# A change to a kernel

A Trainium2 kernel in Tile. Each change is traced through the code before it is run; then its result is given, and at the end why.

## The inputs

From the reference program:

~~~python
D_MODEL = 1024
BATCH = 1
SEQ = 256
DEPTH = 1
N_MIXERS = 4
NORM_EPS = 1e-6
GLA_HEADS = 4
GLA_DK = D_MODEL // 2
GLA_DV = D_MODEL
GLA_RANK = 16
GLA_TAU = 16.0
GLA_CHUNK = 64
GLA_IN = 2 * GLA_DK + 2 * GLA_DV + GLA_RANK
RWKV_HEAD = 64
RWKV_HEADS = D_MODEL // RWKV_HEAD
RWKV_DECAY_RANK = 64
RWKV_A_RANK = 64
RWKV_GATE_RANK = 128
RWKV_GN_EPS = 64e-5
RWKV_SHIFT_MIXES = 6
SB_HEADS = 16
SB_HEAD_DIM = D_MODEL // SB_HEADS
SB_BLOCK = 128
ML_HEADS = 4
ML_DK = D_MODEL // 2
ML_DV = D_MODEL
ML_CHUNK = 64
ML_IN = 2 * ML_DK + 2 * ML_DV + 2 * ML_HEADS
FFN_DIM = 2816
CONV_WIDTH = 3
ATT_HEADS = 8
ATT_HEAD_DIM = 128
KV_LATENT = 256
IDX_HEADS = 8
IDX_DIM = 64
TOPK_MAX = 256
Q_BLOCK = 128
ATT_SCALE = ATT_HEAD_DIM ** -0.5
INDEX_SCALE = (IDX_HEADS ** -0.5) * (IDX_DIM ** -0.5)
DN_HEADS = 8
DN_DK = 128
DN_DV = 128
CONV_WIDTH_2 = 4
CHUNK = 64
N_GROUPS = 4
EXPERTS_PER_GROUP = 8
N_EXPERTS = N_GROUPS * EXPERTS_PER_GROUP
EXPERT_TOPK = 2
EXPERT_FF = 512
MOE_BLOCK = 128
def setup_inputs(seed=0):
    out = dict(first_inputs(seed))
    for name, value in second_inputs(seed + 1).items():
        if name != "x":
            out[name + "_2"] = value
    return out
def setup_inputs(seed=0):
    import zlib
    import numpy as np
    out = dict(_drawn_inputs(seed))
    spreads = {}
    factors = {'l0_gla_out_norm': 2.958,
     'l0_norm2': 2.858,
     'l0_ffn_conv_b': 2.822,
     'b_ada_2': 3.515,
     'kv_norm_g_2': 7.494,
     'dn_norm_g_2': 31.643}
    for name, (base, spread) in spreads.items():
        noise = np.random.default_rng([zlib.crc32(name.encode()), seed]).standard_normal(out[name].shape)
        drawn = base * np.exp(spread * noise) if base else spread * noise
        out[name] = jnp.asarray(drawn.astype(out[name].dtype))
    for name, factor in factors.items():
        out[name] = (out[name] * factor).astype(out[name].dtype)
    return out
~~~

## The kernel

This version passes the check below. Parts that the changes do not touch are left out, as marked.

~~~python
import itertools
from contextlib import ExitStack
import numpy as np
import concourse.bass as bass
import concourse.tile as tile
from concourse import mybir
F32 = mybir.dt.float32
F32R = mybir.dt.float32r
I32 = mybir.dt.int32
AF = mybir.ActivationFunctionType
ALU = mybir.AluOpType
AX = mybir.AxisListType.X
PSUM = bass.MemoryType.PSUM
DRAM = bass.MemoryType.DRAM
T, D = 256, 1024
FF = 2816
NE = 32
CAP = 64
NRAW, NHI, NLO = 6, 4, 4
N_WO, N_UP, DN_ADA = 5, 4, range(18)
BIG = 1e30
ALPHA = float(2.0 ** 0.25)
ATT_SCALE = 128.0 ** -0.5
IDX_SCALE = (8.0 ** -0.5) * (64.0 ** -0.5)
C_COLS = {}
# ... lines 26 to 28 left out
    same = (s // 64) == (t // 64)
# ... lines 30 to 44 left out
    for tb in range(2):
# ... lines 46 to 56 left out
CONST = constants()
N_KEEP = C_COLS["u16"][0]
V_SIZES = [("gcw", 66), ("ucw", 66), ("gcb", 22), ("ucb", 22), ("cvw", 96), ("c", 8), ("bada", 48), ("fn", 8), ("lg", 8),
           ("lb", 8)]
V_COLS = {}
# ... lines 62 to 65 left out
V_N = _o
R_NAMES = ["norm1", "out_norm", "norm2", "ln_g1", "ln_b1"]
R_N = len(R_NAMES) * 1024
S_SIZES = [("kvg", 256), ("dng", 128), ("alog", 8), ("dtb", 8)]
S_COLS = {}
# ... lines 71 to 74 left out
S_N = _o
def build(tc, I, out, dbg=None):
    nc = tc.nc
    with ExitStack() as ctx:
        _build(ctx, tc, nc, I, out, dbg or {})
def _build(ctx, tc, nc, I, out, dbg):
    pe, act, dve, pool = nc.tensor, nc.scalar, nc.vector, nc.gpsimd
    keep = ctx.enter_context(tc.tile_pool(name="keep", bufs=1))
    wp = ctx.enter_context(tc.tile_pool(name="wp", bufs=3))
    resp = ctx.enter_context(tc.tile_pool(name="resp", bufs=2))
    xsp = ctx.enter_context(tc.tile_pool(name="xsp", bufs=1))
    smp = ctx.enter_context(tc.tile_pool(name="smp", bufs=4))
    pm = ctx.enter_context(tc.tile_pool(name="pm", bufs=4, space=PSUM))
    ps = ctx.enter_context(tc.tile_pool(name="ps", bufs=4, space=PSUM))
    dp = ctx.enter_context(tc.tile_pool(name="dp", bufs=1, space=DRAM))
    def tap(name, ap):
        if name in dbg:
            nc.sync.dma_start(out=dbg[name], in_=ap)
    def bank(pool_=None, name="bank"):
        p = ps if pool_ is None else pool_
        return p.tile([128, 512], F32, tag="b", name=name)
    xres = resp.tile([128, 2, 1024], F32, tag="res", name="xres")
    cst = keep.tile([128, N_KEEP], F32, name="cst")
    rstk = ExitStack()
    rp = rstk.enter_context(tc.tile_pool(name="early", bufs=1, side="right", reuse_waits="tile"))
    cst2 = rp.tile([128, CONST.shape[1] - N_KEEP], F32, name="cst2")
    junks = ExitStack()
    junkp = junks.enter_context(tc.tile_pool(name="junkp", bufs=2, side="right", reuse_waits="tile"))
    adas = ExitStack()
    adap = adas.enter_context(tc.tile_pool(name="ada", bufs=1))
    gla = ExitStack()
    gp = gla.enter_context(tc.tile_pool(reuse_waits="tile", name="gla", bufs=1))
    def g4(shape, name):
        return gp.tile([128] + list(shape), F32, tag="g4", name=name, bufs=8)
# ... lines 109 to 113 left out
    mhalf = keep.tile([128, 32], F32, name="mhalf")
    pool.memset(mhalf, -0.5)
    vec = rp.tile([128, V_N], F32, name="vec")
    svec = rp.tile([128, S_N], F32, name="svec")
    def C(n):
        o, s = C_COLS[n]
        return cst[:, o:o + s] if o < N_KEEP else cst2[:, o - N_KEEP:o - N_KEEP + s]
    def V(n):
        o, s = V_COLS[n]
        return vec[:, o:o + s]
    def SV(n):
        o, s = S_COLS[n]
        return svec[:, o:o + s]
    ident = C("ident")
    def row(n, pl, eng=None, **kw):
        r = pl.tile([128, 1024], F32, name="row_" + n, **kw)
        i = R_NAMES.index(n)
        (eng or pool).dma_start(out=r, in_=I["rows"][i * 1024:(i + 1) * 1024].partition_broadcast(128))
        return r
    lo_last, hi_last = [None], [None]
    pins = []
    def wload(src, kn, cn):
        raw = wp.tile([128, kn, cn], F32, tag="raw", name="raw", bufs=NRAW)
        nc.sync.dma_start(out=raw, in_=src)
        lo = wp.tile([128, kn, cn], F32R, tag="lo", name="wlo", bufs=NLO)
        hi = wp.tile([128, kn, cn], F32R, tag="hi", name="whi", bufs=NHI)
        with ExitStack() as st:
            if pins:
                for i in pins.pop(0):
                    st.enter_context(tc.issue_after(i))
            hi_last[0] = act.activation(out=hi, in_=raw, func=AF.Copy).ins
            lo_last[0] = dve.tensor_tensor(out=lo, in0=raw, in1=hi.bitcast(F32), op=ALU.subtract).ins
        return hi, lo
    def kslice(w, k0, kn, c0, cn):
        return w[k0 * 128:(k0 + kn) * 128, c0:c0 + cn].rearrange("(k p) n -> p k n", p=128)
    mm_last = [None]
    def mm3(o, ah, al, bh, bl, start, stop, **kw):
        pe.matmul(o, lhsT=ah, rhs=bh, start=start, stop=False, **kw)
        pe.matmul(o, lhsT=ah, rhs=bl, start=False, stop=False, **kw)
        mm_last[0] = pe.matmul(o, lhsT=al, rhs=bh, start=False, stop=stop, **kw).ins
    def linB_(xs, w, c0, ncols, sink):
        xh, xl = xs
        for ct in range(-(-ncols // 256)):
# ... lines 157 to 167 left out
    def linA_(xs, w, K, c0, sink, head=1, tail=1, fine=1):
        xh, xl = xs
        KT = K // 128
        for ct in range(2):
            p = [bank(pm) for _ in range(2)]
            def part(tb, k0, kn, hi, lo, cs=slice(0, 512)):
                ts = slice(tb * 128, (tb + 1) * 128)
                for k in range(kn):
                    kk = k0 + k
                    mm3(p[tb][:, cs], xh[:, kk, ts], xl[:, kk, ts], hi[:, k, cs], lo[:, k, cs], kk == 0, kk == KT - 1, skip_group_check=fine > 1)
# ... lines 178 to 197 left out
    def turns(*gens):
        gens = list(gens)
        while gens:
            for g in list(gens):
                try:
                    next(g)
                    yield
                except StopIteration:
                    gens.remove(g)
    def run(*gens):
        for _ in turns(*gens):
            pass
    def linA(*a, **k):
        run(linA_(*a, **k))
    def linB(*a, **k):
        run(linB_(*a, **k))
    def xtile(slot, dt=F32, name="xt", shape=(8, 256)):
        return xsp.tile([128] + list(shape), dt, tag=f"x{slot}", name=name)
    def split_pair(h, l):
        return xtile(h, F32R, "xh"), xtile(l, F32R, "xl")
    def tsplit_block(src, tb, xs, scale=1.0):
        xh, xl = xs
        for kq in range(2):
# ... lines 221 to 232 left out
    def rsqrt(ms, eps, n):
        a = smp.tile([128, n], F32, tag="rs_a", name="rs_a")
        r = smp.tile([128, n], F32, tag="rs_r", name="rs_r")
        dve.tensor_scalar(out=a, in0=ms, scalar1=eps, scalar2=None, op0=ALU.add)
        pool.tensor_tensor(out=r, in0=a, in1=mhalf[:, :n], op=ALU.pow)
        return r
    def junk():
        return junkp.tile([128, 516], F32, tag="junk", name="junk")
    def rms_stat(src, n, scale):
        if n <= 512:
            ms = smp.tile([128, 1], F32, tag="ms", name="ms")
            act.activation(out=junk()[:, :n], in_=src, func=AF.Square, scale=scale, accum_out=ms)
            return rsqrt(ms, 1e-6, 1)
        m2 = smp.tile([128, 2], F32, tag="ms2", name="ms2")
        for i in range(2):
            half_stat(m2, i, src[:, i * 512:(i + 1) * 512])
        return half_rms(m2)
    def half_stat(m2, i, src):
        act.activation(out=junk()[:, :512], in_=src, func=AF.Square, scale=1 / 32.0, accum_out=m2[:, i:i + 1])
    def half_rms(m2):
        a = smp.tile([128, 1], F32, tag="rs_a1", name="rs_a1")
        r = smp.tile([128, 1], F32, tag="rs_r1", name="rs_r1")
        dve.scalar_tensor_tensor(out=a, in0=m2[:, 0:1], scalar=1e-6, in1=m2[:, 1:2], op0=ALU.add, op1=ALU.add)
        pow_last[0] = pool.tensor_tensor(out=r, in0=a, in1=mhalf[:, :1], op=ALU.pow).ins
        return r
    xs1 = split_pair(0, 1)
    def norm_split(src, g, tmp, tb, xs, r):
        for c in range(2):
            cs = slice(c * 512, (c + 1) * 512)
            dve.scalar_tensor_tensor(out=tmp[:, cs], in0=src[:, cs], scalar=r, in1=g[c], op0=ALU.mult, op1=ALU.mult)
        return tsplit_block(tmp, tb, xs)
    n1h = n1[:, 0:512], n1[:, 512:1024]
    va = gp.tile([128, 2, 1024], F32, name="va")
    def sink_v(ct, tb, p):
        act.activation(out=va[:, tb, ct * 512:(ct + 1) * 512], in_=p, func=AF.Copy)
    gv = linA_(xs1, I["l0_gla_w_in"], 1024, 1024, sink_v, head=2)
    r1 = rms_stat(xres[:, 0], 1024, 1 / 32.0), rms_stat(xres[:, 1], 1024, 1 / 32.0)
    for tb in range(2):
# ... lines 271 to 278 left out
    condT = adap.tile([128, 8], F32, name="condT")
    ada_acc = {}
    modT = adap.tile([128, 6, 8], F32, name="modT")
    def ada(m, kk):
        raw = wp.tile([128, 1024], F32, tag="raw", name="raw_a", bufs=NRAW)
        nc.sync.dma_start(out=raw, in_=I["w_ada_2"][0][kk * 128:(kk + 1) * 128, m * 1024:(m + 1) * 1024])
        if kk == 0:
            ada_acc[m] = adap.tile([128, 1024], F32, tag="ada", name="ada_acc")
        acc = ada_acc[m]
        with tc.issue_after(lo_last[0]):
# ... lines 289 to 291 left out
            else:
                dve.scalar_tensor_tensor(out=acc, in0=raw, scalar=cs, in1=acc, op0=ALU.mult, op1=ALU.add)
        if kk == 7:
            for jq in range(2):
                p = bank()
                pv = p.rearrange("p (j t) -> p j t", j=4)
                for j in range(4):
                    jj = jq * 4 + j
                    pe.transpose(pv[:, j], acc[:, jj * 128:(jj + 1) * 128], ident)
                jv = junk()[:, :512].rearrange("p (j t) -> p j t", j=4)
                for j in range(4):
# ... lines 303 to 306 left out
    def adas_():
        while ada_todo:
            ada(*ada_todo.pop(0))
            yield
    ada_gen = adas_()
    def ada_with(g):
        for _ in g:
            next(ada_gen, None)
            yield
    rowscr = dp.tile([9, 1024], F32, name="rowscr")
    ro = adap.tile([128, 9, 8], F32, name="ro")
    gbt = keep.tile([128, 2, 8], F32, name="gbt")
    sh1_, sc1_, gt1_, sh2_, sc2_, gt2_ = (modT[:, m] for m in range(6))
    def rows_out(n0, n):
        p = bank()
        pe.transpose(p[0:n * 8, 0:128], ro[:, n0:n0 + n].rearrange("p n j -> p (n j)"), ident)
        oT = adap.tile([n * 8, 128], F32, name=f"oT{n0}")
        dve.tensor_copy(out=oT, in_=p[0:n * 8, 0:128])
        pool.dma_start(out=rowscr[n0:n0 + n].rearrange("n (j c) -> (n j) c", j=8), in_=oT)
    def rows_a():
        dve.scalar_tensor_tensor(out=ro[:, 0], in0=sc1_, scalar=1.0, in1=V("fn"), op0=ALU.add, op1=ALU.mult)
        dve.tensor_scalar(out=ro[:, 1], in0=V("fn"), scalar1=ALPHA, scalar2=None, op0=ALU.mult)
        dve.tensor_copy(out=ro[:, 2], in_=sh1_)
        rows_out(0, 3)
    def rows_b():
        dve.tensor_scalar(out=ro[:, 3], in0=gt1_, scalar1=1.0, scalar2=None, op0=ALU.add)
        dve.tensor_scalar(out=ro[:, 4], in0=gt2_, scalar1=1.0, scalar2=None, op0=ALU.add)
        dve.scalar_tensor_tensor(out=ro[:, 5], in0=sc2_, scalar=1.0, in1=V("lg"), op0=ALU.add, op1=ALU.mult)
        dve.scalar_tensor_tensor(out=ro[:, 6], in0=sc2_, scalar=1.0, in1=V("lb"), op0=ALU.add, op1=ALU.mult)
        dve.tensor_tensor(out=ro[:, 6], in0=ro[:, 6], in1=sh2_, op=ALU.add)
        dve.tensor_scalar(out=ro[:, 7], in0=V("lg"), scalar1=ALPHA, scalar2=None, op0=ALU.mult)
        dve.tensor_scalar(out=ro[:, 8], in0=V("lb"), scalar1=ALPHA, scalar2=None, op0=ALU.mult)
        dve.tensor_copy(out=gbt, in_=ro[:, 5:7])
        rows_out(3, 6)
    def spread(src, n, ct):
        p = bank()
        for j in range(4):
            r = n * 8 + ct * 4 + j
            pe.matmul(p[:, j * 128:(j + 1) * 128], lhsT=ident[0:src.shape[0], r:r + 1].to_broadcast([src.shape[0], 128]), rhs=src, start=True, stop=True)
        return p
    def spread_to(out, src, n):
        for ct in range(2):
            act.activation(out=out[:, ct * 512:(ct + 1) * 512], in_=spread(src, n, ct), func=AF.Copy)
        return out
    def scrow(src, name, pl, **kw):
        r = pl.tile([128, 1024], F32, name=name, **kw)
        pool.dma_start(out=r, in_=src.partition_broadcast(128))
        return r
    with gla:
        w = I["l0_gla_w_in"]
        wup = gp.tile([17, 512], F32, name="wup")
        with tc.issue_after(pow_last[0]):
            pool.dma_start(out=wup, in_=I["wup"])
            onorm = row("out_norm", gp)
        al = gp.tile([32, 256], F32, name="al")
# ... lines 362 to 364 left out
        def sink_q(ct, p):
            act.activation(out=qT[:, ct * 2:ct * 2 + 2], in_=p, func=AF.Copy, scale=128.0 ** -0.5)
        def sink_k(ct, p):
            act.activation(out=kT[:, ct * 2:ct * 2 + 2], in_=p, func=AF.Copy)
        def sink_r(ct, tb, p):
            s = slice(ct * 512, (ct + 1) * 512)
            g = gp.tile([128, 512], F32, tag="gr", name="gr", bufs=2)
            act.activation(out=g, in_=p, func=AF.Silu)
            dve.tensor_tensor(out=og[tb][:, s], in0=og[tb][:, s], in1=g, op=ALU.mult)
        run(gv)
        with tc.issue_after(hi_last[0]):
            act.activation(out=condT, in_=V("c"), func=AF.Silu)
        linB(xs1, I["wal"], 0, 128, lambda ct, p: dve.tensor_copy(out=al[0:16], in_=p[0:16, 0]))
        la = g4([2, 512], "la")
        a = g4([2, 512], "la_a")
        pl = [bank() for _ in range(2)]
        for tb in range(2):
# ... lines 382 to 385 left out
        for tb in range(2):
# ... lines 387 to 415 left out
        for tb in range(2):
# ... lines 417 to 427 left out
        S = [None] * 4
        msq = [smp.tile([128, 4], F32, tag="gms", name="gms", bufs=2) for _ in range(2)]
        og = []
        for tb in range(2):
            og.append(g4([1024], "og"))
            for h in range(4):
# ... lines 434 to 437 left out
                for half in range(2):
# ... lines 439 to 443 left out
                    if n < 3:
                        sp = bank()[:, 0:256]
                        pe.matmul(sp, lhsT=ket[rs, tb, h], rhs=va[rs, tb, vs], start=True, stop=True)
                        sn = gp.tile([128, 256], F32, tag=f"S{h}", name=f"S{h}", bufs=2)
# ... lines 448 to 457 left out
        for tb in range(2):
            tsplit_block(og[tb], tb, xs2)
    x1 = resp.tile([128, 2, 1024], F32, tag="res", name="x1")
    def sink_res(xin, xout, m2, more=None):
        def f(ct, tb, p):
            s = slice(ct * 512, (ct + 1) * 512)
            dve.tensor_tensor(out=xout[:, tb, s], in0=p, in1=xin[:, tb, s], op=ALU.add)
            half_stat(m2[tb], ct, xout[:, tb, s])
            if more:
                more(tb, s)
        return f
    def ms2s():
        return [smp.tile([128, 2], F32, tag="ms2", name="ms2") for _ in range(2)]
# ... lines 471 to 475 left out
    scr = [[dp.tile([8 * 16512], F32, name=f"scr{i}{hg}") for hg in range(2)] for i in range(2)]
    xs3 = split_pair(0, 1)
    hst = ExitStack()
    hp_ = hst.enter_context(tc.tile_pool(reuse_waits="tile", name="hrow", bufs=1))
    with tc.tile_pool(reuse_waits="tile", name="ffn", bufs=2) as fp:
# ... lines 481 to 483 left out
        for tb in range(2):
            ia, iv = norm_split(x1[:, tb], n2h, fp.tile([128, 1024], F32, tag="xn", name="xn2"), tb, xs3, r2[tb])
# ... lines 486 to 492 left out
        hh = fp.tile([128, 22, 256], F32R, name="hh", bufs=1)
        hl = fp.tile([128, 22, 256], F32R, name="hl", bufs=1)
# ... lines 495 to 500 left out
        def conv(p, c, ch, cw, cb, o):
            wv = V(cw).rearrange("p (j c) -> p j c", j=3)
            act.activation(out=o, in_=p[:, c], func=AF.Identity, scale=wv[:, 2, ch:ch + 1], bias=V(cb)[:, ch:ch + 1])
            dve.scalar_tensor_tensor(out=o[:, 1:], in0=p[:, c, :255], scalar=wv[:, 1, ch:ch + 1], in1=o[:, 1:],
                                     op0=ALU.mult, op1=ALU.add)
            dve.scalar_tensor_tensor(out=o[:, 2:], in0=p[:, c, :254], scalar=wv[:, 0, ch:ch + 1], in1=o[:, 2:],
                                     op0=ALU.mult, op1=ALU.add)
        for i in range(11):
            gu = {}
            def sink(nm, cw, cb):
                def f(ct, p):
                    o = fp.tile([128, 2, 256], F32, tag=nm, name=nm)
                    for c in range(2):
                        conv(p, c, i * 2 + c, cw, cb, o[:, c])
                    gu[nm] = o
                return f
# ... lines 517 to 525 left out
        xp = resp.tile([128, 2, 1024], F32, tag="res", name="xp")
        h1 = [fp.tile([128, 1024], F32, tag="xn", name=f"h1{i}") for i in range(2)]
        m2xp = ms2s()
        def scaled(tb, s):
            dve.tensor_tensor(out=h1[tb][:, s], in0=xp[:, tb, s], in1=sc1[:, s], op=ALU.mult)
# ... lines 531 to 544 left out
        for tb in range(2):
# ... lines 546 to 553 left out
    def sink_z(ct, tb, p):
        zv = ytok[tb].rearrange("p (h t) -> p h t", h=8)[:, ct * 4:ct * 4 + 4]
        act.activation(out=zv, in_=h4(p), func=AF.Silu)
        pool.tensor_tensor(out=zv, in0=zv, in1=SV("dng")[:, None, :].to_broadcast([128, 4, 128]), op=ALU.mult)
# ... lines 558 to 562 left out
        for tb in range(2):
# ... lines 564 to 568 left out
    dst = dstk.enter_context(tc.tile_pool(reuse_waits="tile", name="second", bufs=1))
    dnk = ExitStack()
    dnp = dnk.enter_context(tc.tile_pool(reuse_waits="tile", name="dn", bufs=1))
    sbc = ExitStack()
    sb = sbc.enter_context(tc.tile_pool(reuse_waits="tile", name="idx", bufs=1))
    def q4(shape=(128, 4, 256), name="q4", bufs=1):
        return sb.tile(list(shape), F32, tag=name, name=name, bufs=bufs)
    cqk = [dst.tile([128, 8, 256], F32, tag="cq", name="cqk0")]
    ytok = [dnp.tile([128, 1024], F32, name=f"ytok{i}") for i in range(2)]
    bc4 = lambda ap: ap[:, :, None].to_broadcast([128, 4, 128])
    mg = resp.tile([128, 2, 1024], F32, tag="res", name="mg")
    g1_ = dst.tile([128, 2, 1024], F32, name="g1_")
    def sink_g(t):
        def f(ct, tb, p):
            act.activation(out=t[:, tb, ct * 512:(ct + 1) * 512], in_=p, func=AF.Tanh, scale=0.5)
        return f
    def sink_b(t, fin):
        def f(ct, tb, p):
            g = t[:, tb, ct * 512:(ct + 1) * 512]
            dve.scalar_tensor_tensor(out=g, in0=g, scalar=1.0, in1=p, op0=ALU.add, op1=ALU.mult)
            if fin:
                dve.tensor_tensor(out=g, in0=g, in1=g1_[:, tb, ct * 512:(ct + 1) * 512], op=ALU.add)
        return f
    kidx = sb.tile([128, 256], F32, name="kidx")
    smT = sb.tile([128, 256], F32, name="smT")
    def sink_sm(ct, p):
        act.activation(out=kidx[0:64], in_=p[0:64, 0], func=AF.Copy)
        act.activation(out=smT[64:96], in_=p[64:96, 0], func=AF.Copy)
    linB(xsh, I["wsm"], 0, 128, sink_sm)
    pool.dma_start(out=kidx[64:128], in_=kidx[0:64])
    smt = sb.tile([128, 2, 24], F32, name="smt")
    p = bank()
    for tb in range(2):
# ... lines 602 to 607 left out
        hi, lo = wload(kslice(w, k0, 4, 1024, 256), 4, 256)
        for tb in range(2):
# ... lines 610 to 613 left out
    for tb in range(2):
        r = rms_stat(pv[:, tb], 256, 1 / 16.0)
        dve.scalar_tensor_tensor(out=kv[:, tb], in0=pv[:, tb], scalar=r, in1=SV("kvg"), op0=ALU.mult, op1=ALU.mult)
    kvh = dst.tile([128, 2, 256], F32R, name="kvh")
    kvl = dst.tile([128, 2, 256], F32R, name="kvl")
# ... lines 619 to 621 left out
        for tb in range(2):
# ... lines 623 to 627 left out
    wi = sb.tile([128, 2, 8], F32, name="wi")
    dve.tensor_scalar(out=wi, in0=smt[:, :, 0:8], scalar1=IDX_SCALE, scalar2=None, op0=ALU.mult)
    mb = []
    for tb in range(2):
        Sk = 128 * (tb + 1)
        acc = sb.tile([128, 256], F32, tag="iacc", name="iacc", bufs=2)
        for h in range(8):
# ... lines 635 to 637 left out
            rl = sb.tile([128, 256], F32, tag="rl", name="rl", bufs=3)
# ... lines 639 to 645 left out
        v0 = sb.tile([128, 256], F32, tag="tkv", name="tkv", bufs=2)
        v1 = sb.tile([128, 256], F32, tag="tkv", name="tkw", bufs=2)
# ... lines 648 to 651 left out
        for it in range(8):
            m8 = sb.tile([128, 8], F32, tag="m8", name="m8", bufs=2)
            dve.max(out=m8, in_=v0[:, :Sk])
            dve.match_replace(out=v0[:, :Sk], in_to_replace=m8, in_values=v0[:, :Sk], imm_value=-3e38)
        m = dst.tile([128, 256], F32, tag="mb", name="mb", bufs=2)
# ... lines 657 to 659 left out
    cqk.append(xtile(0, name="cqk1"))
    cvs = xtile(1, name="cvs")
    def dn_conv(hg, *others):
        cv = {"q": cqk[hg][:, 0:4], "k": cqk[hg][:, 4:8], "v": cvs[:, hg * 4:hg * 4 + 4]}
        ssq = smp.tile([128, 2, 2, 4], F32, tag="ssq", name="ssq", bufs=2)
        convs = []
        for i, (nm, base) in enumerate((("q", 0), ("k", 8), ("v", 16))):
# ... lines 667 to 691 left out
        def allc():
            for g in convs:
                yield from g
        return cv, ssq, turns(allc(), *others)
    def s16(name, n=8):
        return dst.tile([128, 2, n], F32, name=name)
    b8 = lambda ap: ap[:, None, :].to_broadcast([128, 2, 8])
    av, bv = smt[:, :, 8:16], smt[:, :, 16:24]
    za = sb.tile([128, 2, 8], F32, name="za")
    zb = sb.tile([128, 2, 8], F32, name="zb")
# ... lines 702 to 707 left out
    ea = sb.tile([128, 8], F32, name="ea")
# ... lines 709 to 711 left out
    be = s16("be")
# ... lines 713 to 715 left out
    GG = s16("GG", 16)
    p = bank()
    pv = p[:, 0:32].rearrange("p (t c) -> p t c", t=2)
    for tb in range(2):
# ... lines 720 to 722 left out
    G, GL = GG[:, :, 0:8], GG[:, :, 8:16]
# ... lines 724 to 728 left out
    wr = sb.tile([128, 8, 36], F32, name="wr")
    pool.dma_start(out=wr, in_=I["wr"].rearrange("(k p) n -> p k n", p=128))
    wgb = [keep.tile([128, 8, 36], F32, name="wg"), sb.tile([128, 8, 36], F32, name="wb")]
    wgs = sb.tile([128, 2, 36], F32, name="wgs")
    wst = keep.tile([128, 2, 36], F32, name="wst")
# ... lines 734 to 743 left out
    sb = sbc.enter_context(tc.tile_pool(reuse_waits="tile", name="dnb", bufs=1))
    def dtile(shape, name, bufs=1):
        return sb.tile([128] + list(shape), F32, tag=name, name=name, bufs=bufs)
    def turned(src):
        p = bank()
        for h in range(4):
            pe.transpose(h4(p)[:, h], src[:, h:h + 1].to_broadcast([128, 128]), ident)
        return p
    def dn_prep_a(hg, cv, ssq):
# ... lines 753 to 755 left out
        rqk = smp.tile([128, 2, 2, 4], F32, tag="rqk", name="rqk", bufs=2)
# ... lines 757 to 761 left out
        bk = smp.tile([128, 2, 4], F32, tag="bk", name="bk", bufs=2)
        kg = smp.tile([128, 2, 4], F32, tag="kg", name="kg", bufs=2)
        kt_ = smp.tile([128, 2, 4], F32, tag="kt", name="kt", bufs=2)
# ... lines 765 to 767 left out
        AT = dtile((2, 4, 128), "AT")
        qkT = dst.tile([128, 2, 4, 128], F32, tag="qkT", name="qkT", bufs=2)
        gl = smp.tile([128, 2, 4, 2], F32, tag="gl", name="gl", bufs=2)
        for tb in range(2):
# ... lines 772 to 801 left out
        W = dtile((512,), "am", 2)[0:64, 0:256].rearrange("p (a b) -> p a b", a=16)
# ... lines 803 to 811 left out
    def dn_prep_b(hg, d, others, n):
# ... lines 813 to 815 left out
        TT = dtile((2, 4, 128), "TT")
# ... lines 817 to 819 left out
        for tb in range(2):
# ... lines 821 to 833 left out
        for tb in range(2):
# ... lines 835 to 839 left out
        for l in (4, 5):
# ... lines 841 to 844 left out
            for tb in range(2):
                am = dtile((4, 128), "am", 2)
                pool.tensor_tensor(out=am, in0=AT[:, tb], in1=C(f"m{l}")[:, None, :].to_broadcast([128, 4, 128]), op=ALU.mult)
                X = dtile((4, 128), "X", 2)
# ... lines 849 to 862 left out
        for tb in range(2):
# ... lines 864 to 868 left out
    def dn_chunks(hg, d):
# ... lines 870 to 872 left out
        for n in range(4):
# ... lines 874 to 894 left out
            def inter(start):
                for h in range(4):
                    pe.matmul(pov[rs, h], lhsT=qd[:, h, n * 64:(n + 1) * 64], rhs=St[:, h], start=start and h == 0, stop=False, skip_group_check=True)
# ... lines 898 to 906 left out
            if half == 1:
# ... lines 908 to 911 left out
                ms = smp.tile([128, 4], F32, tag="ms4", name="ms4", bufs=2)
                dve.tensor_reduce(out=ms, in_=jv, op=ALU.add, axis=AX)
                dve.tensor_scalar(out=ms, in0=ms, scalar1=1 / 128.0, scalar2=1e-6, op0=ALU.mult, op1=ALU.add)
                rr = smp.tile([128, 4], F32, tag="rr4", name="rr4", bufs=2)
# ... lines 916 to 925 left out
    qa = dst.tile([128, 8, 256], F32, tag="cq", name="qa")
    def sink_qa(ct, p):
        act.activation(out=qa[:, ct * 2:ct * 2 + 2], in_=p, func=AF.Copy)
    kth, vat = [], []
    def kv_():
        wuk, wuv = (I[n][0].rearrange("h (k p) d -> p (h k) d", p=128) for n in ("w_uk_2", "w_uv_2"))
        for hp in range(4):
            if hp % 2 == 0:
                hi, lo = wload(wuk[:, hp * 4:hp * 4 + 8], 8, 128)
                kth.append(dst.tile([128, 4, 256], F32, tag="qkT", name="kth", bufs=2))
            p = bank(pm)
            pv = p.rearrange("p (c t) -> p c t", c=2)
            for c in range(2):
                hd = hp * 2 + c
                for k in range(2):
                    j = hd % 4 * 2 + k
                    mm3(pv[:, c], hi[:, j], lo[:, j], kvh[:, k], kvl[:, k], k == 0, k == 1)
            act.activation(out=kth[hp // 2][:, (hp % 2) * 2:(hp % 2) * 2 + 2], in_=pv, func=AF.Copy)
            yield
        vt = xtile(2, name="vat", shape=(2, 1024))
        vat.extend([vt[:, 0], vt[:, 1]])
        for ct in range(2):
            hi, lo = wload(wuv[:, ct * 8:ct * 8 + 8], 8, 128)
            hv = hi.rearrange("p (h k) d -> p k h d", k=2)
            lv = lo.rearrange("p (h k) d -> p k h d", k=2)
            for tb in range(2):
                p = bank(pm)
# ... lines 953 to 957 left out
                yield
    def more():
        yield from linA_(xsh, w, 1024, 7000, sink_g(g1_))
        yield from linB_(xsh, w, 0, 1024, sink_qa)
        yield from kv_()
    g1 = more()
    dn_prep_b(1, d1, g1, NB1)
    dn_chunks(1, d1)
    run(g1)
    ydn = split_pair(3, 0)
    for tb in range(2):
        tsplit_block(ytok[tb], tb, ydn)
        tap(f"ytok{tb}", ytok[tb])
    sbc.close()
    dnk.close()
    junks.close()
    rstk.close()
    pre = ctx.enter_context(tc.tile_pool(reuse_waits="tile", name="pre", bufs=1, side="right"))
    rowsT = pre.tile([48, 128], F32, name="rowsT")
    pool.dma_start(out=rowsT, in_=rowscr[3:9].rearrange("n (j c) -> (n j) c", j=8))
    sbc = ExitStack()
    sb = sbc.enter_context(tc.tile_pool(reuse_waits="tile", name="att", bufs=1))
    plist = []
    ahead = []
    for pr in range(NE // 2):
        for nm in ("w_gate_2", "w_up_2"):
            for kk in range(4):
                plist.append((pr, nm, kk, I[nm][0, 2 * pr:2 * pr + 2, kk * 256:(kk + 1) * 256, :].rearrange("e (p k) n -> p e (k n)", k=2)))
        for q in ([pr - 1] if pr and pr != MID + 1 else []) + ([pr] if pr in (MID, NE // 2 - 1) else []):
            for kk in range(4):
                plist.append((q, "w_down_2", kk, I["w_down_2"][0].rearrange("e r n -> (e r) n")[2 * q * 512:(2 * q + 2) * 512, kk * 256:(kk + 1) * 256].rearrange("(q p) n -> p q n", p=128)))
        ahead.append(len(plist))
    ring = [("raw", NRAW), ("lo", NLO), ("hi", NHI)]
    ring = [(wp, t, n) for i in range(max(NRAW, NHI, NLO)) for t, n in ring if i < n] + [("pf", "half", 1)]
    pf, pe_, res_ = ("pf", "pf", NPF), (pre, "pe", NPE), (resp, "res", 2)
    x_ = [(xsp, f"x{i}", 1) for i in range(4)]
    big = [(k - 100, t) for k, t in enumerate([pe_] * NPE + [x_[3], x_[0]] + [pf] * (NPF - 1))] + [(k - 50, t) for k, t in enumerate([x_[1], x_[2], pf])] + [(JOIN, res_)]
    half = [(k - 80, t) for k, t in enumerate(ring)]
    cyc = []
    for i in range(len(plist)):
        big.sort(key=lambda t: t[0])
        if big[0][0] <= half[1][0]:
            cyc.append(big.pop(0)[1])
            big.append((i, cyc[-1]))
        else:
            cyc.append((half.pop(0)[1], half.pop(0)[1]))
            half += [(i, t) for t in cyc[-1]]
    wt = {}
    cnt = [0]
    def wpiece(n=1):
        for _ in range(n):
            if cnt[0] == len(plist):
                return
            pr, nm, kk, src = plist[cnt[0]]
            slot = cyc[cnt[0]]
            cnt[0] += 1
            fm = "p (q n) -> p q n"
            if len(slot) == 2:
                for e, (pl, tg, bf) in enumerate(slot):
                    pl = mp if pl == "pf" else pl
                    t = pl.tile([128, 1024], F32, tag=tg, name="wmoe", bufs=bf)
                    d, s = (t, src[:, e]) if nm != "w_down_2" else (t.rearrange(fm, q=4), src[:, e * 4:e * 4 + 4])
                    nc.sync.dma_start(out=d, in_=s)
                    wt[pr, nm, kk, e] = t
            else:
                pl, tg, bf = slot
                pl = mp if pl == "pf" else pl
                t = pl.tile([128, 2, 1024], F32, tag=tg, name="wmoe", bufs=bf)
                nc.sync.dma_start(out=t if nm != "w_down_2" else t.rearrange("p e (q n) -> p (e q) n", q=4), in_=src)
                for e in range(2):
                    wt[pr, nm, kk, e] = t[:, e]
    yatt = xtile(1, F32R, "yatth"), sb.tile([128, 8, 256], F32R, name="yattl")
    for tb in range(2):
        Sk = 128 * (tb + 1)
        ts = slice(tb * 128, (tb + 1) * 128)
        for hp in range(4):
# ... lines 1034 to 1036 left out
            for c in range(2):
                hd = hp * 2 + c
                pe.matmul(pv[:, c], lhsT=qa[:, hd, ts], rhs=kth[hd // 4][:, hd % 4, :Sk], start=True, stop=True)
            dve.scalar_tensor_tensor(out=s, in0=pv, scalar=ATT_SCALE, in1=mb[tb][:, None, :Sk].to_broadcast([128, 2, Sk]),
                                     op0=ALU.mult, op1=ALU.add)
            mx = smp.tile([128, 2], F32, tag="mx", name="mx")
            dve.tensor_reduce(out=mx, in_=s, op=ALU.max, axis=AX)
            dve.tensor_scalar(out=mx, in0=mx, scalar1=-1.0, scalar2=None, op0=ALU.mult)
            sums = smp.tile([128, 2], F32, tag="sums", name="sums")
# ... lines 1046 to 1052 left out
            for kc in range(tb + 1):
                for h in range(2):
                    pe.transpose(pv[:, kc, h], s[:, h, kc * 128:(kc + 1) * 128], ident)
            pT = q4((128, 2, 2, 128), name="pT", bufs=2)
            act.activation(out=pT[:, :tb + 1], in_=pv, func=AF.Copy)
# ... lines 1058 to 1065 left out
            dve.tensor_tensor(out=ol, in0=pv, in1=oh.bitcast(F32), op=ALU.subtract)
    tap("yatt_h", yatt[0].bitcast(F32))
    tap("yatt_l", yatt[1].bitcast(F32))
    for _ in linA_(ydn, I["w_br_dn_2"][0], 1024, 0, sink_b(g1_, False)):
        if cnt[0] < NPE:
            wpiece()
    wpiece(2)
# ... lines 1073 to 1076 left out
    mp = ctx2.enter_context(tc.tile_pool(reuse_waits="tile", name="moe", bufs=2))
    xsm = split_pair(1, 2)
    for tb in range(2):
        tsplit_block(mg[:, tb], tb, xsm, scale=0.5)
    gt1 = spread_to(mp.tile([128, 1024], F32, name="gt1", tag="xg", bufs=1), rowsT, 0)
    gbi = mp.tile([128, 2, 4, 2], F32, name="gbi", bufs=1)
    for n in range(2):
        pool.dma_start(out=gbi[:, n], in_=rowscr[5 + n].rearrange("(q p k) -> p q k", q=4, k=2))
    def mt(shape, name):
        return mp.tile([128] + list(shape), F32, name=name, bufs=1)
    lst = [smp.tile([128, 4, 6], F32, tag="bnst", name="bnst") for _ in range(2)]
    v3 = resp.tile([128, 2, 1024], F32, tag="res", name="v3")
    v3T = mp.tile([128, 8, 256], F32, tag="pf", name="v3T", bufs=NPF)
    plg = [bank() for _ in range(2)]
    late = []
    def sink_o(c, tb, p):
# ... lines 1093 to 1101 left out
        for q in range(c, c + n, 256):
            dve.bn_stats(out=lst[tb][:, q // 256], in_=v3[:, tb, q:q + 256])
        def more():
            p = bank()
            pv = p.rearrange("p (k t) -> p k t", k=4)
            for i, k in enumerate(ks):
                pe.transpose(pv[:, i], v3[:, tb, k * 128:(k + 1) * 128], ident)
            act.activation(out=v3T[:, ks[0]:ks[-1] + 1, tb * 128:(tb + 1) * 128], in_=pv[:, 0:len(ks)], func=AF.Copy)
            yield 1
            for k in ks:
                pe.matmul(plg[tb][:, 0:36], lhsT=v3T[:, k, tb * 128:(tb + 1) * 128], rhs=wgb[0][:, k], start=k == 0, stop=k == 7)
# ... lines 1113 to 1118 left out
    def lstat(st):
        mvv = smp.tile([128, 2], F32, tag="bnmv", name="bnmv")
        dve.bn_aggr(out=mvv, in_=st)
        return mvv[:, 0:1], rsqrt(mvv[:, 1:2], 1e-5, 1)
    halves = [slice(0, 512), slice(512, 1024)]
    lg = mt([2, 36], "lg")
    mrs = []
    n3 = v3
# ... lines 1127 to 1131 left out
    def route(tb):
        m, r = lstat(lst[tb])
        nm = smp.tile([128, 1], F32, tag="nm", name="nm")
# ... lines 1135 to 1139 left out
        for cs in halves:
# ... lines 1141 to 1159 left out
    def onehots(pr, tb):
        return dve.tensor_tensor(out=dms[pr][:, tb], in0=pos[:, tb, 2 * pr:2 * pr + 2, None].to_broadcast([128, 2, 64]),
                                 in1=C("io64")[:, None, :].to_broadcast([128, 2, 64]), op=ALU.is_equal).ins
    def pick(p, pr, f4, tb):
        for f in range(4):
            ff = f4 * 4 + f
            pe.matmul(p[:, f * 128:(f + 1) * 128], lhsT=n3[:, tb, (ff // 2) * 256 + ff % 2:(ff // 2) * 256 + 256:2], rhs=dms[pr][:, tb].rearrange("p e c -> p (e c)"),
                      start=tb == 0 and f == 0, stop=tb == 1, skip_group_check=True)
    dms = {0: mp.tile([128, 2, 2, 64], F32, tag="dm", name="dm", bufs=1)}
# ... lines 1169 to 1197 left out
    def gather(pr):
        if pr:
            dms[pr] = mp.tile([128, 2, 2, 64], F32, tag="dm", name="dm", bufs=1)
            for tb in range(2):
                onehots(pr, tb)
        dm = dms[pr]
        xg = mp.tile([128, 8, 128], F32, tag="xg", name="xg", bufs=1)
        for f4 in range(2):
            p = picked[f4] if pr == 0 else bank()
            pv = p.rearrange("p (k t) -> p k t", k=4)
            for tb in range(2 if pr else 0):
                pick(p, pr, f4, tb)
            for f in range(4):
                ff = f4 * 4 + f
                act.activation(out=xg[:, ff], in_=pv[:, f], func=AF.Identity, scale=gbi[:, 0, ff // 2, ff % 2:ff % 2 + 1],
                               bias=gbi[:, 1, ff // 2, ff % 2:ff % 2 + 1])
        if pr == 0:
            with tc.issue_after(idm):
                gates()
        dg = dm
        for tb in range(2):
            dve.tensor_tensor(out=dg[:, tb], in0=dm[:, tb], in1=Gm[:, tb, 2 * pr:2 * pr + 2, None].to_broadcast([128, 2, 64]), op=ALU.mult)
        p = bank()
        pv = p[:, 0:256].rearrange("p (k t) -> p k t", k=2)
        for tb in range(2):
            pe.transpose(pv[:, tb], dg[:, tb].rearrange("p e c -> p (e c)"), ident)
        cT = mp.tile([128, 2, 128], F32, tag="cT", name="cT", bufs=3)
        act.activation(out=cT, in_=pv, func=AF.Copy)
        return xg, cT
    NP = NE // 2
# ... lines 1228 to 1235 left out
    novi = mp.tile([1, 1], I32, name="novi", bufs=1)
    dve.tensor_copy(out=novi, in_=p[0:1, 0:1])
    dve.tensor_tensor(out=gov, in0=gov, in1=Gm, op=ALU.mult)
    normT = mp.tile([16, 128], F32, name="normT", bufs=1)
    pool.dma_start(out=normT, in_=I["rows"][3072:5120].rearrange("(q c) -> q c", q=16))
    def overflow():
        def wdyn(nm, kk, rows, shape, e):
            t = mp.tile([128] + shape, F32, tag="xg", name="wdyn", bufs=1)
            pool.dma_start(out=t, in_=I[nm][0, bass.ds(e, 1), kk * rows:(kk + 1) * rows, :].rearrange("o (k p) n -> p (o k) n", p=128))
            return t
        nover = nc.values_load(novi[0:1, 0:1], min_val=0, max_val=1024)
        with tc.If(nover > 0):
            with tc.For_i(0, NE, 1) as e:
                for tb in range(2):
                    a = mp.tile([128, 512], F32, tag="hs", name="oh", bufs=1)
                    for nm in ("w_gate_2", "w_up_2"):
                        gu = bank()
                        for kk in range(4):
                            t = wdyn(nm, kk, 256, [2, 512], e)
                            for k in range(2):
                                f = kk * 2 + k
                                p = bank()
                                pe.transpose(p[:, 0:128], n3[:, tb, f * 128:(f + 1) * 128], ident)
                                hk = mp.tile([128, 128], F32, tag="ye", name="hk")
                                act.activation(out=hk, in_=p[:, 0:128], func=AF.Identity, scale=gbt[:, 0, f:f + 1], bias=gbt[:, 1, f:f + 1])
                                pe.matmul(gu, lhsT=hk, rhs=t[:, k], start=f == 0, stop=f == 7)
                        if nm == "w_gate_2":
                            act.activation(out=a, in_=gu, func=AF.Silu)
                        else:
                            dve.tensor_tensor(out=a, in0=a, in1=gu, op=ALU.mult)
                    p = bank()
                    pv = p.rearrange("p (k t) -> p k t", k=4)
                    for k in range(4):
                        pe.transpose(pv[:, k], a[:, k * 128:(k + 1) * 128], ident)
                    hT = mp.tile([128, 4, 128], F32, tag="hT", name="ohT", bufs=1)
                    act.activation(out=hT, in_=pv, func=AF.Copy)
                    py = [bank() for _ in range(2)]
                    for kk in range(4):
                        t = wdyn("w_down_2", kk, 128, [1, 1024], e)
                        for ct, cs in enumerate(halves):
                            pe.matmul(py[ct], lhsT=hT[:, kk], rhs=t[:, 0, cs], start=kk == 0, stop=kk == 3)
                    for ct, cs in enumerate(halves):
                        a = mp.tile([128, 512], F32, tag="hs", name="oy", bufs=1)
                        dve.scalar_tensor_tensor(out=a, in0=py[ct], scalar=gov[:, tb, bass.ds(e, 1)], in1=gt2[:, cs], op0=ALU.mult, op1=ALU.mult)
                        pe.matmul(yps[tb][ct], lhsT=ident, rhs=a, start=False, stop=False, skip_group_check=True)
    fst = [smp.tile([128, 4, 6], F32, tag="bnst", name="bnst") for _ in range(2)]
    def gate_up(pr, xg):
        gps = {}
        for nm in ("w_gate_2", "w_up_2"):
            p = bank()
            for k in range(8):
                for e in range(2):
                    es = slice(e * 64, e * 64 + 64)
                    pe.matmul(p[es], lhsT=xg[:, k, es], rhs=wt[pr, nm, k // 2, e][:, (k % 2) * 512:(k % 2) * 512 + 512], start=k == 0, stop=k == 7)
            gps[nm] = p
        hs_ = mp.tile([128, 512], F32, tag="hs", name="hs", bufs=1)
        act.activation(out=hs_, in_=gps["w_gate_2"], func=AF.Silu)
        dve.tensor_tensor(out=hs_, in0=hs_, in1=gps["w_up_2"], op=ALU.mult)
        return hs_
    def turn(hs_):
        p = bank()
        pv = p.rearrange("p (k t) -> p k t", k=4)
        for k in range(4):
            pe.transpose(pv[:, k], hs_[:, k * 128:(k + 1) * 128], ident)
        hT = mp.tile([128, 4, 128], F32, tag="hT", name="hT", bufs=1)
        act.activation(out=hT, in_=pv, func=AF.Copy)
        return hT
    def down(pr, hT, cT):
        last = pr == NP - 1
        def combine(c, ye):
            for tb in range(2):
                yq = yps[tb][c // 2][:, c % 2 * 256:c % 2 * 256 + 256]
                pe.matmul(yq, lhsT=cT[:, tb], rhs=ye, start=False, stop=last, skip_group_check=True)
                if last:
                    dve.bn_stats(out=fst[tb][:, c], in_=yq)
        ye = None
        for c in range(4):
            yp = bank()
            for k in range(4):
                for e in range(2):
                    es = slice(e * 64, e * 64 + 64)
                    i = pe.matmul(yp[es, 0:256], lhsT=hT[:, k, es], rhs=wt[pr, "w_down_2", c, e][:, k * 256:(k + 1) * 256], start=k == 0, stop=k == 3)
            if ye is not None:
                with tc.issue_after(i.ins):
                    combine(c - 1, ye)
            ye = mp.tile([128, 256], F32, tag="ye", name="ye")
            dve.tensor_tensor(out=ye, in0=yp[:, 0:256], in1=gt2[:, c * 256:(c + 1) * 256], op=ALU.mult)
        combine(3, ye)
    todo = None
    for pr in range(NP):
# ... lines 1326 to 1328 left out
        if last:
            lgb = mp.tile([128, 2, 1024], F32, tag="pf", name="lgb", bufs=NPF)
            for n in range(2):
                spread_to(lgb[:, n], normT, n)
        hs_, cT_ = gate_up(pr, xg), cT
        if not last and pr != MID:
            xg, cT = gather(pr + 1)
        if pr == 1:
            ax = resp.tile([128, 2, 1024], F32, tag="res", name="ax")
            yps = [[bank(pm) for _ in range(2)] for _ in range(2)]
            gt2 = spread_to(mt([1024], "gt2"), rowsT, 1)
            for ct, cs in enumerate(halves):
                pa, pb = spread(rowsT, 4, ct), spread(rowsT, 5, ct)
                for tb in range(2):
                    dve.tensor_tensor(out=ax[:, tb, cs], in0=n3[:, tb, cs], in1=pa, op=ALU.mult)
                    dve.tensor_tensor(out=ax[:, tb, cs], in0=ax[:, tb, cs], in1=pb, op=ALU.add)
                    pe.matmul(yps[tb][ct], lhsT=ident, rhs=ax[:, tb, cs], start=True, stop=False, skip_group_check=True)
            tap("x3", ax)
        if todo is not None:
            down(*todo)
        todo = pr, turn(hs_), cT_
        if pr == MID or last:
            down(*todo)
            todo = None
        if pr == MID:
            overflow()
            xg, cT = gather(pr + 1)
    mrs = [lstat(fst[tb]) for tb in range(2)]
    fin = mp.tile([128, 2, 1024], F32, tag="pf", name="fin", bufs=NPF)
    for tb in range(2):
        v = fin[:, tb]
        for ct, cs in enumerate(halves):
            dve.scalar_tensor_tensor(out=v[:, cs], in0=yps[tb][ct], scalar=mrs[tb][0], in1=lgb[:, 0, cs], op0=ALU.subtract, op1=ALU.mult)
            dve.scalar_tensor_tensor(out=v[:, cs], in0=v[:, cs], scalar=mrs[tb][1], in1=lgb[:, 1, cs], op0=ALU.mult, op1=ALU.add)
            nc.sync.dma_start(out=out[0, tb * 128:(tb + 1) * 128, cs], in_=v[:, cs])
NPE, NPF, MID, JOIN, N1 = 6, 3, 7, 20, 18
TAIL, ZH, FP_, ZP_, NB0, NB1, FINE = 2, 2, 3, 3, 10, 15, 2
def pack(inputs):
    g = lambda n: np.asarray(inputs[n])
    def fm(a, n):
        return a.reshape(-1, n, 128).transpose(2, 0, 1).reshape(128, -1)
    cw = g("l0_ffn_conv_w")
    cb = g("l0_ffn_conv_b")[None]
    vec = np.concatenate([fm(cw[:, :FF], 22), fm(cw[:, FF:], 22), fm(cb[:, :FF], 22), fm(cb[:, FF:], 22),
                          fm(g("conv_w_2")[0], 24), fm(g("c_2"), 8), fm(g("b_ada_2"), 48), fm(g("final_norm"), 8),
                          fm(g("ln_g_2")[0, 0], 8), fm(g("ln_b_2")[0, 0], 8)], axis=1)
    rows = np.concatenate([g("l0_norm1"), g("l0_gla_out_norm"), g("l0_norm2"), g("ln_g_2")[0, 1], g("ln_b_2")[0, 1]])
    svec = np.concatenate([g("kv_norm_g_2")[0], g("dn_norm_g_2")[0], g("a_log_2")[0], g("dt_bias_2")[0]])
    wup = np.concatenate([g("l0_gla_w_alpha_up"), g("l0_gla_b_alpha")[None]], axis=0)
    wal = np.zeros((D, 128), np.float32)
    wal[:, :16] = g("l0_gla_w_in")[:, 3072:]
    w2 = g("w_in_2")[0]
    wsm = np.zeros((D, 128), np.float32)
    wsm[:, 0:72] = w2[:, 1792:1864]
    wsm[:, 72:88] = w2[:, 4936:4952]
    wr = np.concatenate([g("w_route_grp_2")[0], g("w_route_exp_2")[0]], axis=1)
    res = {"cst": CONST, "vec": vec, "rows": rows, "svec": svec, "wup": wup, "wal": wal, "wsm": wsm, "wr": wr}
    for n in DIRECT:
        res[n] = g(n)
    return {k: np.ascontiguousarray(v) for k, v in res.items()}
DIRECT = ["x", "l0_gla_w_in", "l0_gla_w_out", "l0_ffn_w_up", "l0_ffn_w_down", "w_ada_2", "w_in_2", "w_uk_2",
          "w_uv_2", "w_br_att_2", "w_br_dn_2", "w_out_2", "w_gate_2", "w_up_2", "w_down_2"]
def kernel(**inputs):
    import concourse.bacc as _bacc
    from concourse.bass_utils import run_bass_kernel_spmd as _run
    nc = _bacc.Bacc("TRN2", target_bir_lowering=False, num_devices=1)
    arrays, I = {}, {}
    for n, a in pack(inputs).items():
        arrays[f"in_{n}_dram"] = a
        I[n] = nc.dram_tensor(f"in_{n}_dram", a.shape, mybir.dt.from_np(a.dtype), kind="ExternalInput").ap()
    out = nc.dram_tensor("out_0_dram", (1, T, D), F32, kind="ExternalOutput").ap()
    with tile.TileContext(nc) as tc:
        build(tc, I, out)
    r = _run(nc, [arrays], core_ids=[0])
    return r.results[0]["out_0_dram"]
~~~

## The check

Each version is built for the chip and then run in the instruction-level simulator with its race detector on. The run must end, and the outputs must be finite and agree with the reference within bounds. A version can fail by a data race, a semaphore race, a deadlock, NaN or inf, wrong values, a read of memory that it has not written, or a refusal by the build. The simulator fills memory that was never written with NaN and refuses most reads of bytes that still belong to an earlier tile. Tile gives a tile its slot at its first write; tiles of one tag take their slots in the order in which the code first writes them, while other ready work may be reordered; a deadlock over slots is found when the kernel is built. The race detector takes semaphore waits and drains, with what follows from them, as order. Queue order serves between TensorE's matmuls and transposes, except in the row-tile case below; on another engine it does not order a compute instruction's write after an earlier compute instruction's read, whatever the distance. It also counts as data races, when nothing orders them, two engines on one PSUM bank and 32-partition quadrant, reads included; two matmuls from different row tiles of one tiling mode into one bank and quadrant; and two Pool instructions in which different Q7 cores both read or both write the same 16 partitions, the cores being counted from each operand's start partition. A wait on an engine's compute instruction covers its earlier compute instructions. Most reads of SBUF or PSUM bytes last written under another tensor's name are refused, padding included.

## Change 1, to the kernel above

~~~diff
--- before.py
+++ after.py
@@ -338,11 +338,12 @@
         dve.tensor_scalar(out=ro[:, 8], in0=V("lb"), scalar1=ALPHA, scalar2=None, op0=ALU.mult)
         dve.tensor_copy(out=gbt, in_=ro[:, 5:7])
         rows_out(3, 6)
-    def spread(src, n, ct):
-        p = bank()
+    def spread(src, n, ct, p=None):
+        more, p = p is not None, bank() if p is None else p
         for j in range(4):
             r = n * 8 + ct * 4 + j
-            pe.matmul(p[:, j * 128:(j + 1) * 128], lhsT=ident[0:src.shape[0], r:r + 1].to_broadcast([src.shape[0], 128]), rhs=src, start=True, stop=True)
+            pe.matmul(p[:, j * 128:(j + 1) * 128], lhsT=ident[0:src.shape[0], r:r + 1].to_broadcast([src.shape[0], 128]), rhs=src,
+                      start=not more or j == 0, stop=not more, skip_group_check=more)
         return p
     def spread_to(out, src, n):
         for ct in range(2):
@@ -987,11 +988,10 @@
             for kk in range(4):
                 plist.append((q, "w_down_2", kk, I["w_down_2"][0].rearrange("e r n -> (e r) n")[2 * q * 512:(2 * q + 2) * 512, kk * 256:(kk + 1) * 256].rearrange("(q p) n -> p q n", p=128)))
         ahead.append(len(plist))
-    ring = [("raw", NRAW), ("lo", NLO), ("hi", NHI)]
-    ring = [(wp, t, n) for i in range(max(NRAW, NHI, NLO)) for t, n in ring if i < n] + [("pf", "half", 1)]
+    ring = [("pf", "half", 1)] + [(wp, "raw", NRAW)] * NRAW + [(wp, t, NLO) for i in range(NLO) for t in ("lo", "hi")]
     pf, pe_, res_ = ("pf", "pf", NPF), (pre, "pe", NPE), (resp, "res", 2)
     x_ = [(xsp, f"x{i}", 1) for i in range(4)]
-    big = [(k - 100, t) for k, t in enumerate([pe_] * NPE + [x_[3], x_[0]] + [pf] * (NPF - 1))] + [(k - 50, t) for k, t in enumerate([x_[1], x_[2], pf])] + [(JOIN, res_)]
+    big = [(k - 100, t) for k, t in enumerate([pe_] * NPE + [x_[3], x_[0]] + [pf] * (NPF - 1))] + [(k - 50, t) for k, t in enumerate([x_[1], x_[2], pf, res_])]
     half = [(k - 80, t) for k, t in enumerate(ring)]
     cyc = []
     for i in range(len(plist)):
@@ -1002,8 +1002,13 @@
         else:
             cyc.append((half.pop(0)[1], half.pop(0)[1]))
             half += [(i, t) for t in cyc[-1]]
+    ends = sorted(range(4), key=lambda n: max(i for i, t in enumerate(cyc) if t == x_[n]))
     wt = {}
     cnt = [0]
+    piece_last = [None]
+    def load(d, s):
+        with tc.issue_after(piece_last[0]) if piece_last[0] else ExitStack():
+            piece_last[0] = nc.sync.dma_start(out=d, in_=s).ins
     def wpiece(n=1):
         for _ in range(n):
             if cnt[0] == len(plist):
@@ -1017,13 +1022,13 @@
                     pl = mp if pl == "pf" else pl
                     t = pl.tile([128, 1024], F32, tag=tg, name="wmoe", bufs=bf)
                     d, s = (t, src[:, e]) if nm != "w_down_2" else (t.rearrange(fm, q=4), src[:, e * 4:e * 4 + 4])
-                    nc.sync.dma_start(out=d, in_=s)
+                    load(d, s)
                     wt[pr, nm, kk, e] = t
             else:
                 pl, tg, bf = slot
                 pl = mp if pl == "pf" else pl
                 t = pl.tile([128, 2, 1024], F32, tag=tg, name="wmoe", bufs=bf)
-                nc.sync.dma_start(out=t if nm != "w_down_2" else t.rearrange("p e (q n) -> p (e q) n", q=4), in_=src)
+                load(t if nm != "w_down_2" else t.rearrange("p e (q n) -> p (e q) n", q=4), src)
                 for e in range(2):
                     wt[pr, nm, kk, e] = t[:, e]
     yatt = xtile(1, F32R, "yatth"), sb.tile([128, 8, 256], F32R, name="yattl")
@@ -1327,23 +1332,23 @@
         while cnt[0] < ahead[pr]:
             wpiece()
         if last:
-            lgb = mp.tile([128, 2, 1024], F32, tag="pf", name="lgb", bufs=NPF)
+            lgb = xtile(ends[0], name="lgb", shape=(2, 1024))
             for n in range(2):
                 spread_to(lgb[:, n], normT, n)
         hs_, cT_ = gate_up(pr, xg), cT
         if not last and pr != MID:
             xg, cT = gather(pr + 1)
         if pr == 1:
-            ax = resp.tile([128, 2, 1024], F32, tag="res", name="ax")
             yps = [[bank(pm) for _ in range(2)] for _ in range(2)]
             gt2 = spread_to(mt([1024], "gt2"), rowsT, 1)
-            for ct, cs in enumerate(halves):
-                pa, pb = spread(rowsT, 4, ct), spread(rowsT, 5, ct)
+            for ct in range(2):
+                pa = spread(rowsT, 4, ct)
                 for tb in range(2):
-                    dve.tensor_tensor(out=ax[:, tb, cs], in0=n3[:, tb, cs], in1=pa, op=ALU.mult)
-                    dve.tensor_tensor(out=ax[:, tb, cs], in0=ax[:, tb, cs], in1=pb, op=ALU.add)
-                    pe.matmul(yps[tb][ct], lhsT=ident, rhs=ax[:, tb, cs], start=True, stop=False, skip_group_check=True)
-            tap("x3", ax)
+                    spread(rowsT, 5, ct, yps[tb][ct])
+                    for q in range(0, 512, 256):
+                        ax = mp.tile([128, 256], F32, tag="ye", name="ax")
+                        dve.tensor_tensor(out=ax, in0=n3[:, tb, ct * 512 + q:ct * 512 + q + 256], in1=pa[:, q:q + 256], op=ALU.mult)
+                        pe.matmul(yps[tb][ct][:, q:q + 256], lhsT=ident, rhs=ax, start=False, stop=False, skip_group_check=True)
         if todo is not None:
             down(*todo)
         todo = pr, turn(hs_), cT_
@@ -1354,14 +1359,14 @@
             overflow()
             xg, cT = gather(pr + 1)
     mrs = [lstat(fst[tb]) for tb in range(2)]
-    fin = mp.tile([128, 2, 1024], F32, tag="pf", name="fin", bufs=NPF)
+    fin = xtile(ends[1], name="fin", shape=(2, 1024))
     for tb in range(2):
         v = fin[:, tb]
         for ct, cs in enumerate(halves):
             dve.scalar_tensor_tensor(out=v[:, cs], in0=yps[tb][ct], scalar=mrs[tb][0], in1=lgb[:, 0, cs], op0=ALU.subtract, op1=ALU.mult)
             dve.scalar_tensor_tensor(out=v[:, cs], in0=v[:, cs], scalar=mrs[tb][1], in1=lgb[:, 1, cs], op0=ALU.mult, op1=ALU.add)
             nc.sync.dma_start(out=out[0, tb * 128:(tb + 1) * 128, cs], in_=v[:, cs])
-NPE, NPF, MID, JOIN, N1 = 6, 3, 7, 20, 18
+NPE, NPF, MID, N1 = 6, 3, 7, 18
 TAIL, ZH, FP_, ZP_, NB0, NB1, FINE = 2, 2, 3, 3, 10, 15, 2
 def pack(inputs):
     g = lambda n: np.asarray(inputs[n])
~~~

### Trace

1. The diff, hunk by hunk.
- `spread`: optional target bank `p`; with it `start` only at `j == 0`, no `stop`.
- `ring`: same 15 half slots in a new order; `res_` key 20 becomes -47.
- `ends` ranks tags x0..x3 by last use in `cyc`; `load` chains the piece DMAs with `issue_after`.
- `wpiece` calls `load`.
- `lgb` moves from tag "pf" to `x{ends[0]}`.
- `pr == 1`: "res" tile `ax` goes; `yps` banks (pm) seeded by `spread`; `ax` becomes [128,256] under tag "ye".
- `fin` moves to `x{ends[1]}`; `JOIN` removed.

2. Seeding of `yps[tb][ct]`. j=0 has `start=True`, writes columns 0:128 on 128 partitions. The Trainium skill, PSUM — Partial Sum Buffer, states that such a matmul clears the written-bits of the whole bank on the quadrants written, and that a later matmul without the flag overwrites where the bit is clear and adds where it is set. j=1..3 therefore overwrite 128:512 and set the bits. The `ax` matmuls at q=0 and q=256 add. The page's warning about two open groups in one bank does not bite: one `start` per bank, four separate pm tiles. Result is row5 + n3·row4, as before. Rows `r = 40 + ct*4 + j` reach 47, inside `rowsT`'s 48.

3. Same bank, different row tiles? The spread matmuls contract over partitions 0:48, the `ident` matmuls over 0:128; both start at partition 0, so no second row tile of one mode appears. All writers are TensorE, where queue order serves. `dve.tensor_tensor(out=ax, in0=n3..., in1=pa...)` has one PSUM input, and VectorE alone reads `pa`.

4. Tag "ye", 2 slots, 1 KiB. Eight `ax` tiles: each is written by VectorE and read by one matmul that needs only it and the earlier spread. The first `ye` of `down(0)` follows the eighth. ps pressure falls: `pa` only, no `pb`. No cycle forms here.

5. `ends`: `t == x_[n]` compares a 3-tuple, or a pair against a 3-tuple (False). `tc.issue_after(...) if piece_last[0] else ExitStack()` tests an instruction object for truth; first call takes `ExitStack`. `lgb`, `fin` are 8 KiB, the size of x tiles. `JOIN` has no remaining printed use.

6. `plist` order. `ahead` = 8, 20, 32, ... Indices 0-7 gate/up 0; 8-15 gate/up 1; 16-19 down 0; 20-27 gate/up 2; 28-31 down 1. At pr=7: 80-87 gate/up, 88-91 down 6, 92-95 down 7; pr=8: 96-103 only. Total 192.

7. `cyc` by hand. big keys: pe -100..-95, x3 -94, x0 -93, pf -92, -91, x1 -50, x2 -49, pf -48, res -47. half keys -80..-66.
- i=0..5 pe; 6 x3; 7 x0; 8, 9 pf.
- i=10 (half, raw); 11, 12 (raw, raw); 13 (raw, lo); 14, 15 (hi, lo); 16 (hi, lo): keys -68, -67.
- i=17: half = [hi -66, half 10]; -50 <= 10, so x1; 18 x2; 19 pf; 20 res.
- i=21..26 pe (keys 0..5); 27 x3; 28 x0; 29, 30 pf (keys 8, 9 <= 10).
- i=31: big[0] is x1 at 17 > 10, so (hi, half). Then 32 (raw10, raw11), 33 (raw11, raw12), 34 (raw12, raw13), 35 (lo13, hi14), 36 (lo14, hi15), 37 (lo15, hi16).
- i=38: half = [lo16, hi31]; x1; 39 x2; 40 pf; 41 res; 42..47 pe.
The period is about 21.5 pieces: 14 big slots plus 15 halves.

8. Does each tag have the slots `cyc` assumes? raw 6 of 6, lo 4, hi 4 (NLO = NHI = 4, so `bufs=NLO` on "hi" agrees), half 1, pe 6, pf 3 with `v3T` holding one early (the third enters at -48). Tag "res", 2 slots: `mg`, then `v3` (= `n3`), which lives until `gather(15)`. The old code gave `xp`'s slot to `ax` and joined afterwards; now piece 20 takes `xp`'s slot directly. `xp` (as `x2`) is last read in `sink_o`, before the loop over `pr`. `cyc` uses one res entry, which matches the one free slot.

9. Can a piece wait on a consumer that needs a later piece? `load` forces issue order, so a piece blocked on its slot holds all later ones. Piece i reuses a slot from roughly i-21.
- Early: pieces 0-5 in fresh `pre`; 6 (x3) and 7 (x0) wait for `ydn` readers, all traced before; 8, 9 use mp. Pieces 11-16, and the raw half of piece 10, in wp tags: the printed count before the loop is `NPE` + 2; further `wpiece` calls may be in lines left out (1073-1076, 1113-1118, 1141-1197, `N1`). Tile writes one tag in code order and each earlier raw/lo/hi tile is read by code traced before the piece.
- pr=1: loads up to 19; 17, 18 wait for `xsm`, 19 for `v3T`; both are consumed before the loop.
- pr=2 loads 20-31: oldest tenants 0-10 (gate/up 0, 1), consumed in trips 0, 1.
- pr=3 loads 32-43: tenants 10-22. Pieces 16-19 (down 0) were consumed in trip 1; 20-22 (gate 2) in trip 2.
- pr=7 loads 80-95: tenants about 58-74. 68-75 are gate/up 6, consumed in trip 6; 76-79 (down 5) too. Margin: anything below 80 is consumed by code traced earlier, and the reuse distance 20-22 exceeds the batch of 16.
- pr=15 loads 176-191, again 16; tenants below 172. Fine.
Every tenant's readers precede the new write in program order, so program order is a valid schedule.

10. The `If` block at pr=7. Pieces up to 95 are consumed before `overflow()`. The chain edge from piece 96 to piece 95 crosses the block, forwards, from an instruction before it to one after it. The removed `issue`-free loads carried no waits of their own; slot waits stay Tile's. A look-ahead issue in lines 1326-1328 shows only `while cnt[0] < ahead[pr]`.

11. `lgb` and `fin` at the end. `lgb` is written before `gate_up(15)`, so its tenant must be consumed by then: index below 176, or the build deadlocks, since ScalarE/`spread_to` precedes... only in priority; the slot frees once readers run, and `gate_up`/`down` do not need `lgb`. But `spread` holds ps banks of tag "b" until copied. Last uses: x3 at 6, 27, 48, x1 at 17, 38; with period 21 or 22. Continuing: i=48 x3, 49 x0, 50, 51 pf (keys 29, 30 <= half[1]=31); 52 (lo16, hi31)? big[0]=38 > 31, so yes; 53 (half31, raw32), 54-58 five more pairs to keys 37,37; at 59 half = [.., 52]: count 15 = 7 pairs plus one, so 52-58 are seven pairs, 59 x1. The period is exactly 21. x1: 17+21k gives 185; x2 186; x3: 6+21k gives 174; x0 175. `ends` = [3, 0, 1, 2]. Piece 174 is down 13 (trip 14 loads 164-175), consumed in trip 14, before `lgb`. `fin` on x0, tenant 175, likewise. The two tags differ, so `lgb` and `fin` coexist.

12. Space: "ye" size unchanged, no tag grows; "pf" loses two tenants.

13. Weighing. No fault is found in the printed lines. The riskiest new access is `lgb` on x3, closed by `ends` selecting piece 174; next the partial-start group, closed by `start=not more or j == 0`. Residual risk lies in early `wpiece` calls in omitted lines combined with the issue chain. The forecast is a pass.

Verdict before the run: it passes the check (chance of passing: 77 in 100).

### Result

The version passed the check.

## Why change 1 passed

A near version deadlocked:

~~~text
DeadlockException: Deadlock detected!
Tile bank_10267 (needed by I-10268, InstMatmult from kernel.py::1293) is waiting for a slot of tag 'b' of pool 'ps' (bufs=4); all of that tag's slots are held by bank_10243, bank_10249, bank_10255, bank_10261.
Tile lgb_10242 (needed by I-10248, InstActivation from kernel.py::350) is waiting for a slot of tag 'pf' of pool 'moe' (bufs=3); all of that tag's slots are held by wmoe_10196, wmoe_10198, wmoe_10232.
If the tiles on a line above must be live at the same time, raise bufs= for their tag or give some of them another tag.
  line 1404, in kernel: with tile.TileContext(nc) as tc:
~~~

From that version to this one:

~~~diff
--- before.py
+++ after.py
@@ -1003,4 +1003,5 @@
             cyc.append((half.pop(0)[1], half.pop(0)[1]))
             half += [(i, t) for t in cyc[-1]]
+    ends = sorted(range(4), key=lambda n: max(i for i, t in enumerate(cyc) if t == x_[n]))
     wt = {}
     cnt = [0]
@@ -1332,5 +1333,5 @@
             wpiece()
         if last:
-            lgb = mp.tile([128, 2, 1024], F32, tag="pf", name="lgb", bufs=NPF)
+            lgb = xtile(ends[0], name="lgb", shape=(2, 1024))
             for n in range(2):
                 spread_to(lgb[:, n], normT, n)
@@ -1359,5 +1360,5 @@
             xg, cT = gather(pr + 1)
     mrs = [lstat(fst[tb]) for tb in range(2)]
-    fin = mp.tile([128, 2, 1024], F32, tag="pf", name="fin", bufs=NPF)
+    fin = xtile(ends[1], name="fin", shape=(2, 1024))
     for tb in range(2):
         v = fin[:, tb]
~~~

The tightest place is the slot of `lgb` in the last trip. The rule comes from the message and the code: the tenant of that slot must not be released by work that waits for the 'b' banks which the producers of `lgb` hold. The two calls of `spread_to(lgb[:, n], normT, n)` take four 'b' banks together, all of `ps`, and hold them until ScalarE copies into `lgb`.

In the near version `lgb` took tag 'pf'. `cyc` places its big slots with period 21, so the last 'pf' pieces are 176, 177 (gate of pair 15) and 187 (down of pair 14). By their ids these are wmoe_10196, wmoe_10198 and wmoe_10232: pieces 176 to 191 make 23 tiles at two ids each, which runs from 10196 to lgb_10242 and puts piece 187 at 10232. Their readers need a 'b' bank (bank_10267 is needed at line 1293, the matmul of `gate_up`), while bank_10243 to bank_10261 wait for lgb_10242. Tile found that cycle while building.

The original kernel had the same 'pf' line. There `(JOIN, res_)` kept `res_` out of the first round, so the last 'pf' pieces were 175, 176 and 186, and 175 (down 13) was consumed in trip 14 (hand count, not run). Moving `res_` to key -47 shifted them by one.

`lgb = xtile(ends[0], name="lgb", shape=(2, 1024))` closes it. The last uses of x0 to x3 are 175, 185, 186 and 174, so `ends[0]` is 3, and piece 174 is read by `down` in trip 14.

On a chip. No chip run of this version is shown, and a pass in the simulator leaves that open.

The trace in hindsight. The forecast was right. Step 11 decided it: it saw the banks held by `spread`, required a tenant below 176 and found 174.

False words:
- Step 7, "about 21.5 pieces": the period is 21, as step 11 corrected after first writing "period 21 or 22".
- Step 9, "reuse distance 20-22": it is 21 or 22, and 36 for one half slot per round (16 to 52).
- Step 11, "to keys 37,37": pair 58 takes keys 36 and 37.

Step 9 rested on left-out `wpiece` calls. Step 8 named `xp` as the earlier tenant of the free "res" slot; that rests on left-out lines. Steps 5 and 10 rested on unprinted builder behaviour (truth of an instruction object, the edge across `If`). The pass settles these for the build and the simulator only.

To carry over. When a change shifts which tag each prefetched weight piece takes, recount the last pieces of every tag that a later tile shares. Check that the slot is freed by earlier work, and not by matmuls that need the PSUM banks the tile's own producers hold.
